# A change to a kernel

A Trainium2 kernel in Tile for eight cores. Each change is traced through the code before it is run; then its result is given, and at the end why.

## The inputs

From the reference program:

~~~python
D_MODEL = 1024
BATCH = 1
SEQ = 2048
DEPTH = 1
DEC_BATCH = 1
DEC_SEQ = 256
PAST_LEN = 128
D_PLE = 256
CHUNK = 64
N_DIR = 2
EPS = 1e-6
GLA_HEADS = 4
GLA_KEY = D_MODEL // 2
GLA_VAL = D_MODEL
GLA_DK = GLA_KEY // GLA_HEADS
GLA_DV = GLA_VAL // GLA_HEADS
GLA_RANK = 16
GLA_TAU = 16.0
SSD_WIDTH = D_MODEL
SSD_HEADDIM = 64
SSD_HEADS = SSD_WIDTH // SSD_HEADDIM
SSD_GROUPS = 4
SSD_HPG = SSD_HEADS // SSD_GROUPS
SSD_STATE = 128
SSD_CONV = 5
SSD_XBC = SSD_WIDTH + 2 * SSD_GROUPS * SSD_STATE
MIX_WIDTH = GLA_VAL + SSD_WIDTH
SPLIT_SIZES = (GLA_KEY, GLA_KEY, GLA_VAL, GLA_VAL, N_DIR * GLA_RANK,
               SSD_WIDTH, SSD_XBC, N_DIR * SSD_HEADS)
IN_WIDTH = (2 * GLA_KEY + 2 * GLA_VAL + N_DIR * GLA_RANK
            + SSD_WIDTH + SSD_XBC + N_DIR * SSD_HEADS)
kernel_name = "hybrid_gla_ssd_parallel_encoder"
_drawn_inputs = setup_float32
def setup_float32(seed: int = 0) -> dict:
    key = jax.random.key(0)
    ks = jax.random.split(key, 24)
    nrm = jax.random.normal
    f32 = jnp.float32
    dt0 = jnp.exp(jax.random.uniform(ks[12], (DEPTH, N_DIR, SSD_HEADS), f32,
                                     float(np.log(1e-3)), float(np.log(1e-1))))
    return {
        "x_prompt": nrm(ks[0], (BATCH, SEQ, D_MODEL), f32),
        "x_sample": nrm(ks[1], (DEC_BATCH, DEC_SEQ, D_MODEL), f32),
        "p_prompt": nrm(ks[2], (DEPTH, BATCH, SEQ, D_PLE), f32),
        "p_sample": nrm(ks[3], (DEPTH, DEC_BATCH, DEC_SEQ, D_PLE), f32),
        "norm_g": 1.0 + 0.02 * nrm(ks[4], (DEPTH, D_MODEL), f32),
        "w_in": nrm(ks[5], (DEPTH, D_MODEL, IN_WIDTH), f32) * D_MODEL ** -0.5,
        "w_gla_gate": nrm(ks[6], (DEPTH, N_DIR, GLA_RANK, GLA_KEY), f32) * GLA_RANK ** -0.5,
        "b_gla_gate": 0.1 * nrm(ks[7], (DEPTH, N_DIR, GLA_KEY), f32),
        "gla_onorm_g": 1.0 + 0.02 * nrm(ks[8], (DEPTH, GLA_DV), f32),
        "conv_w": nrm(ks[9], (DEPTH, SSD_CONV, SSD_XBC), f32) * SSD_CONV ** -0.5,
        "conv_b": 0.02 * nrm(ks[10], (DEPTH, SSD_XBC), f32),
        "dt_bias": dt0 + jnp.log(-jnp.expm1(-dt0)),
        "a_log": jnp.log(jax.random.uniform(ks[11], (DEPTH, N_DIR, SSD_HEADS), f32, 1.0, 16.0)),
        "d_skip": 1.0 + 0.1 * nrm(ks[13], (DEPTH, SSD_HEADS), f32),
        "ssd_norm_g": 1.0 + 0.02 * nrm(ks[14], (DEPTH, SSD_WIDTH), f32),
        "w_out": nrm(ks[15], (DEPTH, MIX_WIDTH, D_MODEL), f32) * MIX_WIDTH ** -0.5,
        "w_ple_gate": nrm(ks[16], (DEPTH, D_MODEL, D_MODEL), f32) * D_MODEL ** -0.5,
        "w_ple_proj": nrm(ks[17], (DEPTH, D_PLE, D_MODEL), f32) * D_PLE ** -0.5,
        "ple_norm_g": 1.0 + 0.02 * nrm(ks[18], (DEPTH, D_MODEL), f32),
        "final_norm_g": 1.0 + 0.02 * nrm(ks[19], (D_MODEL,), f32),
    }
def setup_float32(seed=0):
    import zlib
    import numpy as np
    out = dict(_drawn_inputs(seed))
    spreads = {}
    factors = {'norm_g': 2.942,
     'b_gla_gate': 4.23,
     'gla_onorm_g': 23.759,
     'conv_b': 20.976,
     'ssd_norm_g': 42.888,
     'ple_norm_g': 200.0,
     'final_norm_g': 22.763,
     'd_skip': 63.655}
    for name, (base, spread) in spreads.items():
        noise = np.random.default_rng([zlib.crc32(name.encode()), seed]).standard_normal(out[name].shape)
        drawn = base * np.exp(spread * noise) if base else spread * noise
        out[name] = __import__('jax').numpy.asarray(drawn.astype(out[name].dtype))
    for name, factor in factors.items():
        out[name] = (out[name] * factor).astype(out[name].dtype)
    return out
def setup_inputs():
    return {k: jnp.asarray(v).astype(jnp.bfloat16) for k, v in setup_float32(0).items()}
~~~

## The kernel

This version passes the check below. Parts that the changes do not touch are left out, as marked.

~~~python
import contextlib
import numpy as np
import ml_dtypes
import concourse.bass as bass
from concourse import mybir
from concourse.expressions import smax, smin
from concourse.replica_groups import get_cc_xor_peer_info
BF = mybir.dt.bfloat16
F32 = mybir.dt.float32
AF = mybir.ActivationFunctionType
ALU = mybir.AluOpType
EPS = 1e-6
NT = 288
CH = [(0, 32), (32, 128), (160, 128)]
# ... lines 15 to 17 left out
def _consts():
# ... lines 19 to 34 left out
    for T in (32, 128):
        mid = T // 2
        p, q = np.arange(T)[:, None], np.arange(T)[None, :]
        one = np.ones((T, 1))
# ... lines 39 to 56 left out
    return t.astype(ml_dtypes.bfloat16)
def _weave(*streams):
    live = [[g, n] for g, n in streams]
    while live:
        for s in list(live):
            for _ in range(s[1]):
# ... lines 63 to 79 stand in the diff
        cp = es.enter_context(tc.tile_pool(name="const", bufs=1))
        ap = es.enter_context(tc.tile_pool(name="act", bufs=1))
        pp = es.enter_context(tc.tile_pool(name="ps", bufs=5, space=bass.MemoryType.PSUM))
        tp = es.enter_context(tc.tile_pool(name="tmp", bufs=2))
        wst = es.enter_context(tc.tile_pool(name="wst", bufs=4))
# ... lines 85 to 90 stand in the diff
            if tag is None:
                turn[0] += 1
                return "py" if turn[0] % 5 in (1, 3) and turn[0] < 10000 else "ps"
            return tag
        def psum(tag=None):
            tag = bank(tag)
            return pp.tile([128, 512], F32, name="ps", tag=tag, bufs=nb[tag])
        def psum16(tag=None):
            tag = bank(tag)
            return pp.tile([128, 1024], BF, name="psb", tag=tag, bufs=nb[tag])
# ... lines 101 to 106 left out
        xpr, xsm = ins["x_prompt"][0], ins["x_sample"][0]
        ppr, psm = ins["p_prompt"][0, 0], ins["p_sample"][0, 0]
        base = pid * 288
        mrow = smin(base + 32, 1792)
        S_.preload_act_table_set("softplus")
# ... lines 112 to 127 left out
        def C(name, rows, w, c0=0):
            return cst[0:rows, co[name] + c0 : co[name] + c0 + w]
# ... lines 130 to 137 left out
        for nm, n in (("norm_g", 8), ("gla_onorm_g", 2), ("ssd_norm_g", 8), ("ple_norm_g", 8)):
            nc.gpsimd.dma_start(out=prm[r0 : r0 + n, 128:256], in_=ins[nm][0].rearrange("(t p) -> t p", p=128))
# ... lines 140 to 142 left out
        gw, gb = ins["w_gla_gate"][0], ins["b_gla_gate"][0]
        for d in range(2):
            nc.sync.dma_start(out=wg[d * 16 : d * 16 + 16, d * 512 : d * 512 + 512], in_=gw[d])
        nc.sync.dma_start(out=wg[32:33, :], in_=gb.rearrange("d k -> (d k)").unsqueeze(0))
        dtb = cp.tile([128, 32], BF, name="dtb")
        nc.sync.dma_start(out=dtb[:], in_=ins["dt_bias"][0].rearrange("d h -> (d h)").partition_broadcast(128))
        alg = cp.tile([128, 32], BF, name="alg")
        dsk = cp.tile([2, 8], BF, name="dsk")
        gd = cp.tile([128, 8, 128], BF, name="gd")
        def late_params(first):
            q = [
                nc.gpsimd.dma_start(out=alg[:], in_=ins["a_log"][0].rearrange("d h -> (d h)").partition_broadcast(128)),
                nc.gpsimd.dma_start(out=prm[0:80, 0:128], in_=ins["conv_w"][0].rearrange("k (t p) -> (k t) p", p=128)),
                nc.gpsimd.dma_start(out=prm[80:96, 0:128], in_=ins["conv_b"][0].rearrange("(t p) -> t p", p=128)),
                nc.gpsimd.dma_start(out=ps_[0][0:32, :], in_=ppr[bass.ds(base, 32), :]),
                nc.gpsimd.dma_start(out=prm[96:104, 0:128], in_=ins["final_norm_g"][:].rearrange("(t p) -> t p", p=128)),
            ]
            with nc.allow_non_contiguous_dma("16 values"):
                q.append(nc.gpsimd.dma_start(out=dsk[:], in_=ins["d_skip"][0].rearrange("(t h) -> h t", h=2)))
            for i in q:
                after(i, first)
        ones = cp.tile([128, 128], BF, name="ones")
# ... lines 165 to 172 stand in the diff
            return w
        wk = wload(512)
        wv = [wload(1024), wload(1536)]
        uT = ap.tile([128, 8, 292], BF, name="uT", tag="uT")
        uTp = ap.tile([128, 8, 296], BF, name="uTp", tag="s1")
        sq3 = cp.tile([128, 3], F32, name="sq3")
# ... lines 179 to 182 left out
        for t in (1, 2, 0):
            n = xs[t].shape[0]
            jk = tp.tile([128, 1024], BF, name="jk", tag="t2k", bufs=6)
            S_.activation(out=jk[0:n, :], in_=xs[t][:], func=AF.Square, accum_out=sq3[0:n, t : t + 1])
        V.tensor_scalar(out=rms[:], in0=sq3[:], scalar1=1.0 / 1024, scalar2=EPS, op0=ALU.mult, op1=ALU.add)
        late_params(G.tensor_tensor(out=rms[:], in0=rms[:], in1=mh[:, 0:3], op=ALU.pow))
        V.tensor_copy(rhb[:], rms[:])
        V.tensor_tensor(out=rlo[:], in0=rms[:], in1=rhb[:], op=ALU.subtract)
        dm = []
        for t in (0, 1, 2):
            n = xs[t].shape[0]
# ... lines 194 to 200 stand in the diff
        V.tensor_copy(flf[:], sel[:, 36:37])
        prT = cp.tile([128, 256], F32, name="prT")
        pt = psum16()
        PE.transpose(pt[:, 0:128], prm[:, 128:256], C("id", 128, 128))
        V.tensor_copy(prT[:, 128:256], pt[:, 0:128])
        cwT = lambda k, t: prT[:, k * 16 + t : k * 16 + t + 1]
        cbT = lambda t: prT[:, 80 + t : 81 + t]
        ngT = lambda k: prT[:, 128 + k : 129 + k]
        goT = lambda k: prT[:, 136 + k : 137 + k]
        gsT = lambda k: prT[:, 138 + k : 139 + k]
        gpT = lambda k: prT[:, 146 + k : 147 + k]
        for k in range(8):
            ps = psum()
            kc = slice(k * 128, k * 128 + 128)
            for i in range(2):
                PE.matmul(ps[:, 32:160], lhsT=x1[:, kc], rhs=dm[1][i][:, 0:128], start=(i == 0), stop=(i == 1))
            for i in range(2):
                PE.matmul(ps[:, 160:288], lhsT=x2[:, kc], rhs=dm[2][i][:, 0:128], start=(i == 0), stop=(i == 1))
            for a, b, f in ((0, 32, 0), (288, 292, 32)):
                for i in range(2):
                    PE.matmul(ps[:, a:b], lhsT=x0[0:36, kc], rhs=dm[0][i][0:36, f : f + b - a], start=(i == 0), stop=(i == 1))
            if k % 2 == 0:
                V.tensor_scalar(out=uT[:, k, :], in0=ps[:, 0:292], scalar1=ngT(k), scalar2=None, op0=ALU.mult)
            else:
                S_.activation(out=uT[:, k, :], in_=ps[:, 0:292], func=AF.Copy, scale=ngT(k))
        def rinv(ps, n, name, dep=None):
            r = tp.tile([128, NT], F32, name=name, tag="rinv")
            for i in (
                S_.activation(out=r[:], in_=ps[:, 0:NT], func=AF.Ln, scale=1.0 / n, bias=EPS),
                S_.activation(out=r[:], in_=r[:], func=AF.Exp, scale=-0.5),
            ):
                if dep is not None:
                    after(i, dep)
            return r
# ... lines 235 to 243 left out
        ps = projT(wsm, 0, M=32)
# ... lines 245 to 248 left out
        ed = [big[:, a : a + 8 * NT].rearrange("p (t n) -> p t n", t=8) for a in (3072, 5376)]
# ... lines 250 to 254 left out
        for c, (o, T) in enumerate(CH):
# ... lines 256 to 267 left out
        for c, (o, T) in enumerate(CH):
            V.scalar_tensor_tensor(out=af[0:T, c, :], in0=dt[0:T, c, :], scalar=-1.0, in1=Am[0:T, :], op0=ALU.mult, op1=ALU.mult)
            V.tensor_copy(ab[0:T, c, :], af[0:T, c, :])
        for dst, src, n in ((2, 0, 32), (38, 32, 256), (0, 288, 2), (294, 290, 2)):
            V.tensor_copy(uTp[:, :, dst : dst + n], uT[:, :, src : src + n])
        for dst, src in ((34, 32), (36, 30)):
# ... lines 274 to 281 left out
        Ee = [ap.tile([32, 512], BF, name="E0"), e12[:, 0:2048], e12[:, 2048:4096]]
# ... lines 283 to 295 left out
        def gate_stream():
            for h in range(4):
                for d in range(2):
                    nm = "fb"[d]
                    ps = psum()
                    for c, (o, T) in enumerate(CH):
                        l = sp[0:T, c, d * 512 + h * 128 : d * 512 + h * 128 + 128]
                        PE.matmul(ps[:, o : o + T], lhsT=l, rhs=C("c%s%d" % (nm, T), T, T), start=True, stop=True)
                        PE.matmul(ps[:, NT + 3 * c : NT + 3 * c + 3], lhsT=l, rhs=C("x%s%d" % (nm, T), T, 3), start=True, stop=True)
                    after(S_.activation(out=kf[:, d, h, :], in_=ps[:, 0:NT], func=AF.Exp, scale=-1.0), ea)
                    S_.activation(out=qf[:, d, h, :], in_=ps[:, 0:NT], func=AF.Exp)
                    S_.activation(out=ex[:, d, h, :], in_=ps[:, NT : NT + 9], func=AF.Exp)
                yield
            V.tensor_scalar(out=ex[:, 0, :, 1:3], in0=ex[:, 0, :, 1:3], scalar1=flag, scalar2=None, op0=ALU.mult)
            V.tensor_scalar(out=ex[:, 1, :, 4:6], in0=ex[:, 1, :, 4:6], scalar1=flag, scalar2=None, op0=ALU.mult)
        def decay_stream():
            for c, (o, T) in enumerate(CH):
                ps = psum()
                PE.matmul(ps[0:T, 0:16], lhsT=C("gt", T, T), rhs=ab[0:T, c, 0:16], start=True, stop=True)
                PE.matmul(ps[0:T, 16:32], lhsT=C("lt", T, T), rhs=ab[0:T, c, 16:32], start=True, stop=True)
                PE.matmul(ps[:, 32:64], lhsT=ones[0:T, :], rhs=ab[0:T, c, :], start=True, stop=True)
                S_.activation(out=tail[0:T, c, :], in_=ps[0:T, 0:32], func=AF.Exp)
                S_.activation(out=Ds[:, c, :], in_=ps[:, 32:64], func=AF.Exp)
            for q, m_ in ((tail, 32), (Ds, 128)):
                V.tensor_scalar(out=q[0:m_, 0, 0:16], in0=q[0:m_, 0, 0:16], scalar1=flf[0:m_, 0:1], scalar2=None, op0=ALU.mult)
                V.tensor_scalar(out=q[:, 1, 16:32], in0=q[:, 1, 16:32], scalar1=flag, scalar2=None, op0=ALU.mult)
            for c, (o, T) in enumerate(CH):
                V.tensor_tensor(out=dtt[0:T, c, :], in0=tail[0:T, c, :], in1=dt[0:T, c, :], op=ALU.mult)
            yield
            for g in range(4):
                for c, (o, T) in enumerate(CH):
# ... lines 327 to 334 stand in the diff
                        PE.matmul(oc, lhsT=la[0:T, 0:T], rhs=C("le", T, T), start=True, stop=False)
                        PE.matmul(oc, lhsT=lb[0:T, 0:T], rhs=C("ge", T, T), start=False, stop=True)
                    S_.activation(out=Ee[c][:, g * 4 * T : (g + 1) * 4 * T], in_=pe_[0:T, 0 : 4 * T], func=AF.Exp)
                    yield
        _weave((gate_stream(), 1), (kv_stream(), 1), (decay_stream(), 1))
        for d in range(2):
            abx = []
            for c, (o, T) in enumerate(CH):
                a_ = tp.tile([128, 1024], BF, name="abx", tag="t2k", bufs=6)
                G.tensor_copy(a_[0:T, :].rearrange("p (h e) -> p h e", e=64), ab[0:T, c, d * 16 : d * 16 + 16].unsqueeze(2).to_broadcast([T, 16, 64]))
                abx.append(a_)
            for t in range(8):
                ps = psum()
                for c, (o, T) in enumerate(CH):
                    PE.matmul(ps[:, o : o + T], lhsT=abx[c][0:T, t * 128 : t * 128 + 128], rhs=C("le" if d == 0 else "ge", T, T), start=True, stop=True)
                S_.activation(out=ed[d][:, t, :], in_=ps[:, 0:NT], func=AF.Exp)
        de = ap.tile([128, 4, 8], F32, name="de")
        V.tensor_scalar(out=de[:, 0, :], in0=ed[0][:, :, 31], scalar1=flag, scalar2=None, op0=ALU.mult)
        V.tensor_tensor(out=de[:, 1, :], in0=ed[0][:, :, 159], in1=de[:, 0, :], op=ALU.mult)
        V.tensor_copy(de[:, 2, :], ed[1][:, :, 160])
        V.scalar_tensor_tensor(out=de[:, 3, :], in0=ed[1][:, :, 32], scalar=flag, in1=de[:, 2, :], op0=ALU.mult, op1=ALU.mult)
        pt = psum16()
        PE.transpose(pt[:, 0:128], prm[:, 0:128], C("id", 128, 128))
        V.tensor_copy(prT[:, 0:128], pt[:, 0:128])
        for m in range(8):
            G.tensor_scalar(out=gd[:, m, :], in0=C("id", 128, 128), scalar1=prT[:, 96 + m : 97 + m], scalar2=None, op0=ALU.mult)
        pd = psum()
        PE.matmul(pd[:, 0:8], lhsT=C("ind", 2, 128), rhs=dsk[:], start=True, stop=True)
        dT = cp.tile([128, 8], F32, name="dT")
        V.tensor_copy(dT[:], pd[:, 0:8])
        xcT = ap.tile([128, 8, NT], BF, name="xcT")
        BT = ap.tile([128, 4, NT], BF, name="BT")
        CT = ap.tile([128, 4, NT], BF, name="CT")
# ... lines 368 to 372 left out
        tt = V.tensor_tensor
# ... lines 374 to 376 left out
        def state(nm):
            return stp.tile([128, 2, 1024], BF, name=nm, tag=nm, bufs=1)
        def conv_stream():
            for gi in range(4):
                w = wload(4128 + gi * 512)
                for j in range(4):
                    t = gi * 4 + j
                    dg = tp.tile([128, 5, 128], BF, name="dg", tag="dg", bufs=2)
                    for k in range(5):
# ... lines 386 to 392 stand in the diff
                        PE.matmul(ps2[:, 0:292], lhsT=dg[:, k, :], rhs=xr[:, k : k + 292], start=(k == 0), stop=(k == 4))
                    dst = xcT[:, t, :] if t < 8 else (BT[:, t - 8, :] if t < 12 else CT[:, t - 12, :])
                    S_.activation(out=dst[:, 0:32], in_=ps2[:, 0:32], func=AF.Silu, bias=cbT(t))
                    S_.activation(out=dst[:, 32:288], in_=ps2[:, 36:292], func=AF.Silu, bias=cbT(t))
                    yield
# ... lines 398 to 400 left out
        def gla_state_stream():
            for c, (o, T) in enumerate(CH):
                kn = tp.tile([128, 1024], BF, name="kn", tag="t2k", bufs=6)
                pt = psum16()
                for d in range(2):
                    for h in range(4):
                        j = d * 512 + h * 128
                        PE.transpose(pt[0:T, j : j + 128], kf[:, d, h, o : o + T], C("id", 128, 128))
                V.tensor_copy(kn[0:T, :], pt[0:T, :])
                yield
                for h in range(4):
                    ps = psum()
# ... lines 413 to 443 left out
        def a2a(dst, src):
            with tc.collective(replica_groups=GROUPS, shared_outs=[dst[:]], sems=1) as cc:
                (recv,) = cc.sems
                inc = cc.remote_dma_broadcast_einops(dst[:], src[:], remote_sem=recv, rearrange="R p S f -> S p R f")
                cc.wait_inc(recv, inc, acquire=[dst[:]])
# ... lines 449 to 453 left out
        H = [state("H%d" % c) for c in range(3)]
        VWs = H[1]
# ... lines 456 to 467 left out
        def ssd_state_stream():
            for c, (o, T) in enumerate(CH):
                pt = psum16()
# ... lines 471 to 480 left out
                pt = psum16()
# ... lines 482 to 507 left out
        zg = ap.tile([128, 8, NT], BF, name="zg", tag="s2")
        zs = ap.tile([128, 8, NT], BF, name="zs", tag="s3")
# ... lines 510 to 517 left out
        def z_stream():
            for j, (col, zt) in enumerate(((2048, zg), (2560, zg), (3104, zs), (3616, zs))):
                w = wload(col)
                for i in range(4):
                    ps = projT(w, i * 128)
                    silus.append(S_.activation(out=zt[:, (j % 2) * 4 + i, :], in_=ps[:, 0:NT], func=AF.Silu))
                    yield
        def glaG():
            rbf = ap.tile([128, 8, 2], F32, name="rbfG")
            tt(out=rbf[:], in0=rbG[:, :, 256:258], in1=rbG[:, :, 258:260], op=ALU.add)
# ... lines 528 to 537 left out
        _weave((q_stream(), 1), (ssd_state_stream(), 1))
        rb2G = glaG()
        rbS = xp.tile([128, 8, 264], BF, name="rbS", tag="rcvS")
        a2a(rbS, sbS)
        yi = xcT
        dD = [tp.tile([128, 4, 128], BF, name="dD%d" % i, tag="dg", bufs=2) for i in range(2)]
# ... lines 544 to 592 stand in the diff
            for c, (o, T) in enumerate(CH):
                pa, pb = psum(), psum()
                for h in range(4):
                    for d, pq in ((0, pa), (1, pb)):
                        PE.matmul(pq[0:T, h * T : h * T + T], lhsT=kf[:, d, h, o : o + T], rhs=qf[:, d, h, o : o + T], start=True, stop=True)
                S_.copy(out=at[0:T, c, 0 : 4 * T], in_=pa[0:T, 0 : 4 * T])
                r3 = lambda a: a.rearrange("p (h i) -> p h i", h=4)
                V.copy_predicated(
                    out=r3(at[0:T, c, 0 : 4 * T]),
                    mask=C("gt", T, T).bitcast(mybir.dt.uint16).unsqueeze(1).to_broadcast([T, 4, T]),
                    data=r3(pb[0:T, 0 : 4 * T]),
                )
                for d in range(2):
                    for h in range(4):
                        V.tensor_scalar(out=qf[:, d, h, o : o + T], in0=qf[:, d, h, o : o + T], scalar1=ex[:, d, h, 3 * c : 3 * c + 1], scalar2=None, op0=ALU.mult)
                        sc = ((None, Dg(0, 0, h), cg[:, 0, h : h + 1]), (cg[:, 2, h : h + 1], Dg(2, 1, h), None))[d][c]
                        if sc is None:
# ... lines 610 to 612 left out
                yield
        gate = []
        def ssdG():
            rbf = ap.tile([128, 8, 4], F32, name="rbfS")
            tt(out=rbf[:], in0=rbS[:, :, 256:260], in1=rbS[:, :, 260:264], op=ALU.add)
# ... lines 618 to 620 left out
            for st in range(7):
                r, q = 7 - st, 6 - st
                t_ = tp.tile([128, 128], BF, name="pm", tag="pm")
                G.tensor_tensor(out=t_[:, 0:64], in0=ob[:, r, 192:256], in1=rbf[:, r, 3:4].to_broadcast([128, 64]), op=ALU.mult)
                G.tensor_tensor(out=ob[:, q, 192:256], in0=t_[:, 0:64], in1=rbS[:, r, 192:256], op=ALU.add)
# ... lines 626 to 628 left out
                gate.append(stt(ob[:, q, 128:192], ob[:, r, 128:192], rbf[:, r, 2:3], rbS[:, r, 128:192]))
            rb2 = xp.tile([128, 8, 256], BF, name="rb2S", tag="rcvS")
            a2a(rb2, ob)
            return rb2
        def gla_out_stream():
            def finish(h, po, sqs, tag):
                pn = psum(tag)
                for b in range(2):
# ... lines 637 to 648 stand in the diff
                    local = ([(VWg[:, 1, vc], 1)], [(St[0][:, 0, vc], 0), (St[2][:, 1, vc], 1)], [(VWg[:, 0, vc], 0)])
                    for c, (o, T) in enumerate(CH):
                        dst = po[b][:, o : o + T]
                        PE.matmul(dst, lhsT=v[0:T, c, vc], rhs=at[0:T, c, h * T : h * T + T], start=(c == 0), stop=False)
                        for st_, d in local[c]:
                            PE.matmul(dst, lhsT=st_, rhs=qf[:, d, h, o : o + T], start=False, stop=False)
                sqs = []
# ... lines 656 to 670 stand in the diff
            pT = tp.tile([128, 1024], BF, name="pT", tag="t2k", bufs=6)
            pt = psum16("pj")
            for k in range(2):
                for c, (o, T) in enumerate(CH):
# ... lines 675 to 691 stand in the diff
            yield
        wov = ins["w_out"][0].rearrange("(k p) n -> p k n", p=128)
        wgv = ins["w_ple_gate"][0].rearrange("(k p) n -> p k n", p=128)
        wo = []
        hp = ap.tile([128, 8, NT], F32, name="hp", tag="s5")
        def wo_load():
            for m in range(4):
                w = wst.tile([128, 16, 256], BF, name="wo", tag="w")
                nc.sync.dma_start(out=w[:], in_=wov[:, :, m * 256 : m * 256 + 256])
                wo.append(w)
        def o_stream():
            for m in range(8):
                mc = slice(m * 128, m * 128 + 128)
                oc = slice((m % 2) * 128, (m % 2) * 128 + 128)
                ps = psum("pj")
                for k in range(8):
                    PE.matmul(ps[:, 0:NT], lhsT=wo[m // 2][:, k, oc], rhs=zg[:, k, :], start=(k == 0), stop=False)
                for c, (o, T) in enumerate(CH):
                    n = xs[c].shape[0]
                    rs = sel[0:36, 0:32] if c == 0 else C("id", 128, 128)
                    PE.matmul(ps[:, o : o + T], lhsT=xs[c][0:n, mc], rhs=rs, start=False, stop=(c == 2))
                S_.copy(out=hp[:, m, :], in_=ps[:, 0:NT])
                yield
        turn[0] = 10000
        en = ap.tile([128, 8, NT], BF, name="en")
        loc = ssd_local_stream()
        att = gla_att_stream()
        for _ in att:
# ... lines 720 to 725 stand in the diff
            after(lnexp, i)
# ... lines 727 to 759 stand in the diff
        ala, alb = [outp.tile([128, 8, 1024], BF, name="al%d" % i) for i in range(2)]
        alc = ap.tile([128, 8, 1024], BF, name="alc", tag="big")
        NG = 8
# ... lines 763 to 773 stand in the diff
            oc = slice((m % 2) * 128, (m % 2) * 128 + 128)
            if ks[0] == 0:
# ... lines 776 to 782 stand in the diff
            tt(out=yr[:, 0:T], in0=ps[:, 0:T], in1=rry[:, oc_], op=ALU.mult)
            (V if i or m % 2 else G).tensor_tensor(out=hT[:, m, oc_], in0=yr[:, 0:T], in1=hp[:, m, oc_], op=ALU.add)
        def gate_step(i, m):
            o, T, al = pieces[i]
            oc_ = slice(o, o + T)
# ... lines 788 to 795 stand in the diff
            S_.activation(out=sq8[:, m, 0:T], in_=hf[:, m, oc_], func=AF.Square)
        def turn_step(i, m):
            o, T, al = pieces[i]
            if m == 0:
# ... lines 800 to 807 stand in the diff
        sq8 = outp.tile([128, 8, 192], BF, name="sq8")
        def send_part(q, pt, pq, o, T, al):
            sf = tp.tile([128, 2], F32, name="sf", tag="sf")
            V.tensor_scalar(out=sf[0:T, 1:2], in0=pq[0:T, :], scalar1=1.0 / 1024, scalar2=EPS, op0=ALU.mult, op1=ALU.add)
            G.tensor_tensor(out=sf[0:T, 0:1], in0=sf[0:T, 1:2], in1=mh[0:T, 0:1], op=ALU.pow)
            my = tp.tile([128, 1024], BF, name="my", tag="t2k", bufs=6)
            S_.activation(out=my[0:T, 0:512], in_=pt[0][0:T, :], func=AF.Copy, scale=sf[0:T, 0:1])
            V.tensor_scalar(out=my[0:T, 512:1024], in0=pt[1][0:T, :], scalar1=sf[0:T, 0:1], scalar2=None, op0=ALU.mult)
            for arm in tc.SwitchCoreId([mybir.EngineType.Pool, mybir.EngineType.SP], n=128):
# ... lines 817 to 825 left out
                for g in (1, 7, 4, 5, 6, 2, 3):
                    a, b = g, g + 1
                    cc.wait_inc(cc.sems[q * NG + g], sum(bin(p.peer_dma_mask).count("1") for p in peers[a:b]), acquire=[al[0:T, a:b]])
                    if g < 7:
                        nc.sync.dma_start(out=o0[g * 288 + o : g * 288 + o + T, :], in_=al[0:T, g, :])
                        continue
                    n = max(0, min(32 - o, T))
                    if n:
# ... lines 834 to 841 stand in the diff
            y_step(0, m)
        late = []
        for i in range(3):
            if i < 2:
                for m in range(3):
                    y_step(i + 1, m)
            for m in range(8):
                gate_step(i, m)
                late.append(m)
                if m >= 3:
                    turn_step(i, late.pop(0))
            for m in range(3, 8 if i < 2 else 0):
                y_step(i + 1, m)
                if late:
                    turn_step(i, late.pop(0))
            while late:
                turn_step(i, late.pop(0))
~~~

## The check

Each version is built for the chip and then run in the instruction-level simulator with its race detector on. The run must end, and the outputs must be finite and agree with the reference within bounds. A version can fail by a data race, a semaphore race, a deadlock, NaN or inf, wrong values, a read of memory that it has not written, or a refusal by the build. The simulator fills memory that was never written with NaN and refuses most reads of bytes that still belong to an earlier tile. Tile gives a tile its slot at its first write; tiles of one tag take their slots in the order in which the code first writes them, while other ready work may be reordered; a deadlock over slots is found when the kernel is built.

## Change 1, to the kernel above

~~~diff
--- before.py
+++ after.py
@@ -63,17 +63,36 @@
                 if next(s[0], "end") == "end":
                     live.remove(s)
                     break
-def _mix(main, side, n):
+def _mix(main, side, n, other=None, every=1):
+    i = 0
     while next(main, "end") != "end":
         for _ in range(n):
             next(side, None)
+        i += 1
+        if other and i % every == 0:
+            next(other, None)
+class _Ordered:
+    def __init__(self, engine, after):
+        self.engine, self.after, self.prev, self.on = engine, after, None, False
+    def start(self):
+        self.on = True
+    def _keep(self, i):
+        if self.on:
+            if self.prev is not None:
+                self.after(i, self.prev)
+            self.prev = i
+        return i
+    def matmul(self, *a, **k):
+        return self._keep(self.engine.matmul(*a, **k))
+    def transpose(self, *a, **k):
+        return self._keep(self.engine.transpose(*a, **k))
 def kernel(tc, ins, outs):
     nc = tc.nc
     pid = nc.partition_id()
     cnp, co, ncol = _consts()
     cdr = nc.inline_tensor(cnp, name="kconst")
     fdr = nc.inline_tensor(_sel(), name="kflags")
-    V, S_, G, PE = nc.vector, nc.scalar, nc.gpsimd, nc.tensor
+    V, S_, G = nc.vector, nc.scalar, nc.gpsimd
     w_in = ins["w_in"][0].rearrange("(k p) n -> p k n", p=128)
     es = contextlib.ExitStack()
     with es:
@@ -85,6 +104,9 @@
         ss_ = contextlib.ExitStack()
         xp = ss_.enter_context(tc.tile_pool(name="xch", bufs=1))
         stp = ss_.enter_context(tc.tile_pool(name="stp", bufs=4))
+        def after(a, b):
+            tc.add_manual_dep(a.ins, b.ins.name, mybir.DependencyInfo(mybir.DependencyClass.NoSync, mybir.DependencyReason.DATA))
+        PE = _Ordered(nc.tensor, after)
         nb = {"pj": 3, "ps": 3, "py": 2}
         turn = [0]
         def bank(tag):
@@ -165,8 +187,6 @@
         V.memset(ones[:], 1.0)
         flf = cp.tile([128, 1], F32, name="flf")
         flag = flf[:, 0:1]
-        def after(a, b):
-            tc.add_manual_dep(a.ins, b.ins.name, mybir.DependencyInfo(mybir.DependencyClass.NoSync, mybir.DependencyReason.DATA))
         def wload(col, n=512):
             w = wst.tile([128, 8, 512], BF, name="w", tag="w")
             nc.sync.dma_start(out=w[:, :, 0:n], in_=w_in[:, :, col : col + n])
@@ -194,7 +214,7 @@
             i_ = sel[0:36, 0:36] if t == 0 else C("id", 128, 128)
             pair = []
             for s in (rms, rlo):
-                m_ = tp.tile([128, 128], BF, name="dm", tag="m1", bufs=12)
+                m_ = tp.tile([128, 128], BF, name="dm", tag="m1", bufs=10)
                 V.tensor_scalar(out=m_[0:n, 0:n], in0=i_, scalar1=s[0:n, t : t + 1], scalar2=None, op0=ALU.mult)
                 pair.append(m_)
             dm.append(pair)
@@ -327,8 +347,8 @@
                     pe_ = psum()
                     for hh in range(4):
                         h = g * 4 + hh
-                        la = tp.tile([128, 128], BF, name="la", tag="m1", bufs=12)
-                        lb = tp.tile([128, 128], BF, name="lb", tag="m1", bufs=12)
+                        la = tp.tile([128, 128], BF, name="la", tag="m1", bufs=10)
+                        lb = tp.tile([128, 128], BF, name="lb", tag="m1", bufs=10)
                         V.tensor_scalar(out=la[0:T, 0:T], in0=C("gt", T, T), scalar1=af[0:T, c, h : h + 1], scalar2=None, op0=ALU.mult)
                         V.tensor_scalar(out=lb[0:T, 0:T], in0=C("lt", T, T), scalar1=af[0:T, c, 16 + h : 17 + h], scalar2=None, op0=ALU.mult)
                         oc = pe_[0:T, hh * T : hh * T + T]
@@ -386,7 +406,7 @@
                         if k < 5:
                             V.tensor_scalar(out=dg[:, k, :], in0=C("id", 128, 128), scalar1=cwT(k, t), scalar2=None, op0=ALU.mult)
                     ps = projT(w, j * 128, pad=True)
-                    xr = tp.tile([128, 296], BF, name="xr", tag="h5", bufs=6)
+                    xr = tp.tile([128, 296], BF, name="xr", tag="h5", bufs=7)
                     S_.copy(out=xr[:], in_=ps[:, 0:296])
                     ps2 = psum("pj")
                     for k in range(5):
@@ -544,49 +564,67 @@
         for t in range(8):
             S_.activation(out=dD[t // 4][:, t % 4, :], in_=C("id", 128, 128), func=AF.Copy, scale=dT[:, t : t + 1])
         def ssd_local_stream():
-            for g in range(4):
-                py = [psum("py"), psum("py")]
-                for j in range(2):
-                    PE.matmul(py[j][:, 0:NT], lhsT=dD[g // 2][:, (2 * g + j) % 4, :], rhs=xcT[:, 2 * g + j, :], start=True, stop=False)
-                for c, (o, T) in enumerate(CH):
-                    ps = psum()
-                    PE.matmul(ps[0:T, 0:T], lhsT=BT[:, g, o : o + T], rhs=CT[:, g, o : o + T], start=True, stop=True)
-                    cbf = tp.tile([128, 128], BF, name="cbf", tag="m1", bufs=12)
-                    cbb = tp.tile([128, 128], BF, name="cbb", tag="m1", bufs=12)
-                    after(tt(out=cbf[0:T, 0:T], in0=ps[0:T, 0:T], in1=C("le", T, T), op=ALU.mult), gate[-1])
-                    tt(out=cbb[0:T, 0:T], in0=ps[0:T, 0:T], in1=C("gt", T, T), op=ALU.mult)
-                    Tm = []
-                    r4 = lambda a: a.rearrange("p (h i) -> p h i", h=4)
-                    for d, cbx in ((0, cbf), (1, cbb)):
-                        t_ = tp.tile([128, 512], BF, name="T%d" % d, tag="T%d" % d)
-                        V.tensor_tensor(out=r4(t_[0:T, 0 : 4 * T]), in0=r4(Ee[c][:, g * 4 * T : (g + 1) * 4 * T]), in1=cbx[0:T, 0:T].unsqueeze(1).to_broadcast([T, 4, T]), op=ALU.mult)
-                        Tm.append(t_)
+            pys = {}
+            def scores(g, c):
+                o, T = CH[c]
+                ps = psum("ps")
+                PE.matmul(ps[0:T, 0:T], lhsT=BT[:, g, o : o + T], rhs=CT[:, g, o : o + T], start=True, stop=True)
+                cbf = tp.tile([128, 128], BF, name="cbf", tag="m1", bufs=10)
+                cbb = tp.tile([128, 128], BF, name="cbb", tag="m1", bufs=10)
+                after(tt(out=cbf[0:T, 0:T], in0=ps[0:T, 0:T], in1=C("le", T, T), op=ALU.mult), gate[-1])
+                tt(out=cbb[0:T, 0:T], in0=ps[0:T, 0:T], in1=C("gt", T, T), op=ALU.mult)
+                Tm = []
+                r4 = lambda a: a.rearrange("p (h i) -> p h i", h=4)
+                for d, cbx in ((0, cbf), (1, cbb)):
+                    t_ = tp.tile([128, 512], BF, name="T%d" % d, tag="T%d" % d)
+                    V.tensor_tensor(out=r4(t_[0:T, 0 : 4 * T]), in0=r4(Ee[c][:, g * 4 * T : (g + 1) * 4 * T]), in1=cbx[0:T, 0:T].unsqueeze(1).to_broadcast([T, 4, T]), op=ALU.mult)
+                    Tm.append(t_)
+                def back():
+                    if c == 0:
+                        pys[g] = [psum("py"), psum("py")]
+                        for j in range(2):
+                            PE.matmul(pys[g][j][:, 0:NT], lhsT=dD[g // 2][:, (2 * g + j) % 4, :], rhs=xcT[:, 2 * g + j, :], start=True, stop=False)
                     for hh in range(4):
                         h = g * 4 + hh
-                        dst = py[hh // 2][(hh % 2) * 64 : (hh % 2) * 64 + 64, o : o + T]
+                        dst = pys[g][hh // 2][(hh % 2) * 64 : (hh % 2) * 64 + 64, o : o + T]
                         for d, xd in ((0, xf), (1, xb)):
                             PE.matmul(dst, lhsT=xd[0:T, c, h * 64 : h * 64 + 64], rhs=Tm[d][0:T, hh * T : hh * T + T], start=False, stop=False)
-                    yield
-                for j in range(2):
-                    t = 2 * g + j
-                    tc_ = slice(t * 128, t * 128 + 128)
-                    ps = psum()
-                    pr = psum()
-                    for (pq, Hx, c) in ((ps, H[0][:, 0, tc_], 1), (ps, VWs[:, 0, tc_], 2), (pr, VWs[:, 1, tc_], 0), (pr, H[2][:, 1, tc_], 1)):
-                        o, T = CH[c]
-                        PE.matmul(pq[:, o : o + T], lhsT=Hx, rhs=CT[:, g, o : o + T], start=True, stop=True)
-                    for pq, d, a, b in ((ps, 0, 32, 288), (pr, 1, 0, 160)):
-                        t_ = tp.tile([128, NT], BF, name="zt", tag="h5", bufs=6)
-                        tt(out=t_[:, a:b], in0=pq[:, a:b], in1=ed[d][:, t, a:b], op=ALU.mult)
-                        PE.matmul(py[j][:, a:b], lhsT=C("id", 128, 128), rhs=t_[:, a:b], start=False, stop=(d == 1))
-                    S_.copy(out=yi[:, t, :], in_=py[j][:, 0:NT])
+                return back
+            def between(g, j):
+                t = 2 * g + j
+                tc_ = slice(t * 128, t * 128 + 128)
+                ps = psum("ps")
+                pr = psum("ps")
+                for pq, Hx, c in ((ps, H[0][:, 0, tc_], 1), (ps, VWs[:, 0, tc_], 2), (pr, VWs[:, 1, tc_], 0), (pr, H[2][:, 1, tc_], 1)):
+                    o, T = CH[c]
+                    PE.matmul(pq[:, o : o + T], lhsT=Hx, rhs=CT[:, g, o : o + T], start=True, stop=True)
+                parts = []
+                for pq, d, a, b in ((ps, 0, 32, 288), (pr, 1, 0, 160)):
+                    t_ = tp.tile([128, NT], BF, name="zt", tag="h5", bufs=7)
+                    tt(out=t_[:, a:b], in0=pq[:, a:b], in1=ed[d][:, t, a:b], op=ALU.mult)
+                    parts.append((d, t_, a, b))
+                def back():
+                    py = pys[g][j]
+                    for d, t_, a, b in parts:
+                        PE.matmul(py[:, a:b], lhsT=C("id", 128, 128), rhs=t_[:, a:b], start=False, stop=(d == 1))
+                    S_.copy(out=yi[:, t, :], in_=py[:, 0:NT])
                     for d, c, i in ((0, 1, 0), (0, 2, 1), (1, 1, 2), (1, 0, 3)):
                         o, T = CH[c]
                         if d == 0:
                             S_.activation(out=ed[d][:, t, o : o + T], in_=ed[d][:, t, o : o + T], func=AF.Copy, scale=de[:, i, t : t + 1])
                         else:
                             G.tensor_scalar(out=ed[d][:, t, o : o + T], in0=ed[d][:, t, o : o + T], scalar1=de[:, i, t : t + 1], scalar2=None, op0=ALU.mult)
+                return back
+            back = None
+            for g in range(4):
+                for front in [lambda c=c: scores(g, c) for c in range(3)] + [lambda j=j: between(g, j) for j in range(2)]:
+                    nxt = front()
+                    if back:
+                        back()
+                    back = nxt
                     yield
+            back()
+            yield
         at = ap.tile([128, 3, 512], BF, name="at", tag="s7")
         qc = ap.tile([128, 2, 4, NT], BF, name="qc", tag="s1")
         def gla_att_stream():
@@ -637,12 +675,13 @@
                     PE.matmul(pn[:, 0:NT], lhsT=ones[:], rhs=sqs[b][:], start=(b == 0), stop=(b == 1))
                 rr = rinv(pn, 256, "ro", lnexp)
                 for b in range(2):
-                    t_ = tp.tile([128, NT], BF, name="ot", tag="h5", bufs=6)
-                    after(V.scalar_tensor_tensor(out=t_[:], in0=po[b][:, 0:NT], scalar=goT(b), in1=rr[:], op0=ALU.mult, op1=ALU.mult), gate[-1])
-                    tt(out=zg[:, 2 * h + b, :], in0=t_[:], in1=zg[:, 2 * h + b, :], op=ALU.mult)
-            prev = None
+                    z_ = zg[:, 2 * h + b, :]
+                    after(V.scalar_tensor_tensor(out=z_, in0=po[b][:, 0:NT], scalar=goT(b), in1=z_, op0=ALU.mult, op1=ALU.mult), gate[-1])
+                for b in range(2):
+                    z_ = zg[:, 2 * h + b, :]
+                    tt(out=z_, in0=z_, in1=rr[:], op=ALU.mult)
             for h in range(4):
-                tag = ("pj", "ps")[h % 2]
+                tag = "pj"
                 po = [psum(tag), psum(tag)]
                 for b in range(2):
                     vc = slice(h * 256 + b * 128, h * 256 + b * 128 + 128)
@@ -656,15 +695,12 @@
                 for b in range(2):
                     for d in range(2):
                         PE.matmul(po[b][:, 0:NT], lhsT=rb2G[:, 2 * h + b, d * 128 : d * 128 + 128], rhs=qc[:, d, h, :], start=False, stop=(d == 1))
-                    sq = tp.tile([128, NT], BF, name="sq", tag="h5", bufs=6)
+                    sq = tp.tile([128, NT], BF, name="sq", tag="h5", bufs=7)
                     S_.activation(out=sq[:], in_=po[b][:, 0:NT], func=AF.Square)
                     sqs.append(sq)
-                if prev:
-                    finish(*prev)
-                prev = (h, po, sqs, tag)
-                yield
-            finish(*prev)
-            yield
+                yield
+                finish(h, po, sqs, tag)
+                yield
         def ple_stream():
             wpp = ap.tile([128, 2, 1024], BF, name="wpp", tag="s9")
             nc.sync.dma_start(out=wpp[:], in_=ins["w_ple_proj"][0].rearrange("(k p) n -> p k n", p=128))
@@ -675,17 +711,18 @@
                     PE.transpose(pt[:, k * NT + o : k * NT + o + T], ps_[c][0:T, k * 128 : k * 128 + 128], C("id", T, T))
             V.tensor_copy(pT[:, 0 : 2 * NT], pt[:, 0 : 2 * NT])
             yield
-            pnn = psum()
+            esq = ap.tile([128, 8, NT], BF, name="esq", tag="uT")
             for m in range(8):
                 ps = psum("pj")
                 for k in range(2):
                     PE.matmul(ps[:, 0:NT], lhsT=wpp[:, k, m * 128 : m * 128 + 128], rhs=pT[:, k * NT : k * NT + NT], start=(k == 0), stop=(k == 1))
                 S_.activation(out=en[:, m, :], in_=ps[:, 0:NT], func=AF.Copy, scale=gpT(m))
-                sq = tp.tile([128, NT], BF, name="sq", tag="h5", bufs=6)
-                S_.activation(out=sq[:], in_=ps[:, 0:NT], func=AF.Square)
-                PE.matmul(pnn[:, 0:NT], lhsT=ones[:], rhs=sq[:], start=(m == 0), stop=(m == 7))
+                S_.activation(out=esq[:, m, :], in_=ps[:, 0:NT], func=AF.Square)
                 if m % 2:
                     yield
+            pnn = psum("pj")
+            for m in range(8):
+                PE.matmul(pnn[:, 0:NT], lhsT=ones[:], rhs=esq[:, m, :], start=(m == 0), stop=(m == 7))
             rr = rinv(pnn, 1024, "re", lnexp)
             for m in range(8):
                 G.tensor_tensor(out=en[:, m, :], in0=en[:, m, :], in1=rr[:], op=ALU.mult)
@@ -720,6 +757,7 @@
             next(zst)
             next(zst)
         rb2S = ssdG()
+        PE.start()
         _mix(zst, loc, 1)
         lnexp = S_.preload_act_table_set("natural_log_exp_and_others")
         for i in silus:
@@ -727,33 +765,27 @@
         wo_load()
         ost = o_stream()
         wpl = ple_stream()
-        _mix(gla_out_stream(), loc, 1)
+        _mix(gla_out_stream(), loc, 1, wpl, 2)
         def ssd_out_stream():
             for t in range(8):
                 g = t // 2
                 for d in range(2):
                     ps = psum(("ps", "pj")[d])
                     PE.matmul(ps[:, 0:NT], lhsT=rb2S[:, t, d * 128 : d * 128 + 128], rhs=CT[:, g, :], start=True, stop=True)
-                    t_ = tp.tile([128, NT], BF, name="zt", tag="h5", bufs=6)
+                    t_ = tp.tile([128, NT], BF, name="zt", tag="h5", bufs=7)
                     tt(out=t_[:], in0=ps[:, 0:NT], in1=ed[d][:, t, :], op=ALU.mult)
                     tt(out=yi[:, t, :], in0=t_[:], in1=yi[:, t, :], op=ALU.add)
                 tt(out=yi[:, t, :], in0=yi[:, t, :], in1=zs[:, t, :], op=ALU.mult)
                 S_.activation(out=zs[:, t, :], in_=yi[:, t, :], func=AF.Copy, scale=gsT(t))
                 S_.activation(out=yi[:, t, :], in_=yi[:, t, :], func=AF.Square)
                 yield
-            pn = psum("py")
-            for t in range(8):
-                PE.matmul(pn[:, 0:NT], lhsT=ones[:], rhs=yi[:, t, :], start=(t == 0), stop=(t == 7))
-            last.append(rinv(pn, 1024, "ry", lnexp))
         wpg = [ap.tile([128, 8, 512], BF, name="wpg%d" % m, tag=("s6", "e12")[m]) for m in range(2)]
         for m in range(2):
             nc.sync.dma_start(out=wpg[m][:], in_=wgv[:, :, m * 512 : m * 512 + 512])
-        last = []
-        _weave((wpl, 1), (loc, 1), (ost, 1), (ssd_out_stream(), 1))
+        _weave((loc, 1), (ost, 1), (wpl, 1), (ssd_out_stream(), 1))
         turn[0] = 0
         ss_.close()
         outp = es.enter_context(tc.tile_pool(name="outp", bufs=1))
-        rry = last[-1]
         hT = ap.tile([128, 8, NT], BF, name="hT", tag="uT")
         hf = ap.tile([128, 8, NT], BF, name="hf", tag="s9")
         o0, o1 = outs[0][0], outs[1][0]
@@ -763,11 +795,6 @@
         pieces = ((0, 104, ala), (104, 104, alb), (208, 80, alc))
         areas = [al[0:T] for _, T, al in pieces]
         cc = es.enter_context(tc.collective(replica_groups=GROUPS, shared_outs=areas, sems=NG * len(areas)))
-        prev = []
-        def chain(i):
-            if prev:
-                after(i, prev.pop())
-            prev.append(i)
         def y_step(i, m, ks=range(8)):
             o, T, al = pieces[i]
             oc_ = slice(o, o + T)
@@ -776,7 +803,7 @@
                 bank_of["y", i, m] = psum("ps")
             ps = bank_of["y", i, m]
             for k in ks:
-                chain(PE.matmul(ps[:, 0:T], lhsT=wo[m // 2][:, k + 8, oc], rhs=zs[:, k, oc_], start=(k == 0), stop=(k == 7)))
+                PE.matmul(ps[:, 0:T], lhsT=wo[m // 2][:, k + 8, oc], rhs=zs[:, k, oc_], start=(k == 0), stop=(k == 7))
             if ks[-1] != 7:
                 return
             yr = outp.tile([128, 192], F32, name="yr", tag="yr", bufs=4)
@@ -788,8 +815,8 @@
             oc = slice((m % 4) * 128, (m % 4) * 128 + 128)
             ps = psum("pj")
             for k in range(8):
-                chain(PE.matmul(ps[:, 0:T], lhsT=wpg[m // 4][:, k, oc], rhs=hT[:, k, oc_], start=(k == 0), stop=(k == 7)))
-            sg = tp.tile([128, NT], BF, name="sg", tag="h5", bufs=6)
+                PE.matmul(ps[:, 0:T], lhsT=wpg[m // 4][:, k, oc], rhs=hT[:, k, oc_], start=(k == 0), stop=(k == 7))
+            sg = tp.tile([128, NT], BF, name="sg", tag="h5", bufs=7)
             S_.activation(out=sg[:, 0:T], in_=ps[:, 0:T], func=AF.Sigmoid)
             tt(out=sg[:, 0:T], in0=sg[:, 0:T], in1=en[:, m, oc_], op=ALU.mult)
             tt(out=hf[:, m, oc_], in0=sg[:, 0:T], in1=hT[:, m, oc_], op=ALU.add)
@@ -800,8 +827,8 @@
                 bank_of["t", i] = [psum("py"), psum("py"), psum("ps")]
             pa, pb, pq = bank_of["t", i]
             pt = pa if m < 4 else pb
-            chain(PE.matmul(pt[0:T, (m % 4) * 128 : (m % 4) * 128 + 128], lhsT=hf[:, m, o : o + T], rhs=gd[:, m, :], start=True, stop=True))
-            chain(PE.matmul(pq[0:T, 0:1], lhsT=sq8[:, m, 0:T], rhs=ones[:, 0:1], start=(m == 0), stop=(m == 7)))
+            PE.matmul(pt[0:T, (m % 4) * 128 : (m % 4) * 128 + 128], lhsT=hf[:, m, o : o + T], rhs=gd[:, m, :], start=True, stop=True)
+            PE.matmul(pq[0:T, 0:1], lhsT=sq8[:, m, 0:T], rhs=ones[:, 0:1], start=(m == 0), stop=(m == 7))
             if m == 7:
                 send_part(i, (pa, pb), pq[:, 0:1], o, T, al)
         bank_of = {}
@@ -834,8 +861,13 @@
                         nc.sync.dma_start(out=o0[2016 + o : 2016 + o + n, :], in_=al[0:n, 7, :])
                     if n < T:
                         nc.sync.dma_start(out=o1[o + n - 32 : o + T - 32, :], in_=al[n:T, 7, :])
-        for m in range(3):
-            y_step(0, m, range(7))
+        pn = psum("py")
+        for t in range(8):
+            if t == 7:
+                for m in range(3):
+                    y_step(0, m, range(7))
+            PE.matmul(pn[:, 0:NT], lhsT=ones[:], rhs=yi[:, t, :], start=(t == 0), stop=(t == 7))
+        rry = rinv(pn, 1024, "ry", lnexp)
         for m in range(3):
             y_step(0, m, (7,))
         for m in range(3, 8):
~~~

### Trace

1. The hunks in order.
   - `_mix` gains `other`/`every`. A new `_Ordered` wraps the tensor engine and, once started, orders each matmul or transpose after the one before.
   - `PE` moves inside the `with`, and `after` moves up within it.
   - Tag `m1` goes from 12 to 10 slots and `h5` from 6 to 7.
   - `ssd_local_stream` is split into fronts and delayed backs; its tags are `ps`, `py`, `m1`, `T0`/`T1`, `h5`.
   - `finish` works in place on `zg` and runs one yield later in the same head. `po` and `pn` are always `pj`.
   - `ple_stream` keeps its squares in `esq`, tag `uT`, and takes `pnn` from `pj`.
   - `PE.start()` follows `ssdG()`. `wpl` advances inside the gla mix. The weave order changes.
   - `chain` goes. The SSD norm (`pn`, `rry`) moves next to the first `y_step` calls.

2. Names. `late_params` and `rinv` use `after`, which now exists earlier. Printed uses of `PE` are `matmul` and `transpose` only, and both are wrapped. The removed `chain` already passed matmul results to `after`, so they carry `.ins`. Both ends of each edge are on one engine, so NoSync is enough for an order; data semaphores are still derived by access. `PE.on` is False until `start`, so earlier code is unaffected.

3. `rry` was `last[-1]` and is now assigned after `y_step` is defined. Does a call read it too early? `y_step(0, m, range(7))` returns at `if ks[-1] != 7: return`, before `rry[:, oc_]`. The calls with `(7,)` come after `rry = rinv(pn, 1024, "ry", lnexp)`. Closed.

4. Space. `m1` loses 2 x 256 = 512 bytes. `h5` gains one slot of its largest tile, `xr`: 296 x 2 = 592 bytes, or 608 if rounded to 32. Growth is under 100 bytes. `esq` needs 8 x 288 x 2 = 4608 bytes in tag `uT`, whose first tile is 8 x 292 x 2 = 4672, so it adds nothing. PSUM stays 3 + 3 + 2 = 8 banks.

5. `m1` with 10 slots. `dm` makes 6 tiles, `la`/`lb` 8 per group and chunk, `cbf`/`cbb` 2 per front. `la`/`lb` are freed by matmuls in code order, and the scores tiles by vector work. None of these needs more than 8 at once. Closed.

6. The fixed tensor order makes a slot cycle the main question: does any matmul wait for a slot whose last reader is a later matmul? Trips of `loc`:
   - Trip 1: front `scores(0,0)`, no back.
   - Trip 2: front `scores(0,1)`, then the back of `scores(0,0)`, which takes both `py`.
   - Trip 4: front `between(0,0)`, back of `scores(0,2)`.
   - Trip 5: front `between(0,1)`, back of `between(0,0)`.
   - Trip 6: front `scores(1,0)`, back of `between(0,1)`, whose copy frees the second `py`.
   - Trip 7: the back of `scores(1,0)` takes both `py` again.

   So `py` is freed in code order before it is retaken.

7. `T0`/`T1` have 2 slots, the pool default. Front c and front c+1 hold one each, and back c frees the first before front c+2 writes. Exactly two suffice. Closed.

8. `ps` has 3 slots. `between(g,1)` takes two while those of `between(g,0)` may be live. Those are freed by `tt(out=t_[:, a:b], in0=pq...)`, vector work that needs only `h5` and `ed`. No later matmul is involved. Closed.

9. `h5` has 7 slots. The worst point in the gla mix is 2 `sq` before `finish`, 2 `zt` from `between(g,0)` and 2 from `between(g,1)`, which is 6. The back of `between(g,0)` runs in that same trip, and `finish` then frees the `sq` pair. Fits.

10. Trip counts. `z_stream` yields 16. Each printed attention yield, three of them, takes two, leaving 10. The first mix gives `loc` 10 trips, groups 0 and 1. The gla mix yields 8 times, giving `loc` through `scores(3,2)`, and `wpl` advances on yields 2, 4, 6, 8. The weave then runs `between(3,0)` with the back of `scores(3,2)`, next `between(3,1)`, then the final back. `ssd_out_stream` reaches t=6 on weave round 7, after `yi[:, 6]` was copied and `ed` rescaled in round 2. The t=7 data is ready from round 3. Every rescale precedes its read in code, so Tile sees the true dependence.

11. `pj` has 3 slots. One head holds two `po` plus `pn`. `wpl` moves only after `finish`, so its `pt` waits for one of the three, such as `po[0]`, freed by the first `scalar_tensor_tensor` in `finish`. That instruction needs `po`, `zg` and the order after `gate[-1]`. The gate op belongs to `ssdG()`, before `PE.start()`, so it waits on no later matmul. `pn` is freed by the Ln after `lnexp`, which follows the Silus of `zst`, all earlier in code. In the weave each `pj` is freed by ScalarE or VectorE. Closed.

12. `finish` operands: `in0=po[b]` is the only PSUM input, and `z_` is in SBUF as `in1` and `out`. The Trainium skill's PSUM page allows one PSUM tensor input per VectorE instruction. The in-place write has identical access patterns, and the second op has two SBUF inputs starting at partition 0. The product is po·g·z·rr, with one bf16 rounding between, as before. Values agree.

13. `esq` in tag `uT`: who still reads `uT`? The last printed projection from it is `z_stream`, exhausted by `_mix(zst, loc, 1)` before `wpl` first runs. `hT` takes the tag later; `esq` is last read by the `pnn` matmuls in the weave. All 8 rows of `esq` are written before that loop. Closed on the printed lines.

14. `wpp` in tag `s9` is now needed by a matmul in the middle of the gla mix. If the earlier holder of `s9` were read by a later gla or `loc` matmul, the fixed order would close a cycle. The deciding allocation of that earlier holder is left out. The printed gla readers show `zg` in `s2`, `at` in `s7`, `qc` in `s1`; nothing printed places a late reader in `s9`. Likewise `hp` in `s5` is written by `ost`, which now follows `loc` in the weave, so the last `scores` back precedes it.

15. End section. `pn` takes one `py`; both were freed by the `yi` copies. Seven norm matmuls, then three seven-step groups in three `ps` banks, then norm t=7, then k=7 for each. Each open group has its own bank, so no start flag clears another's bits. `turn_step` later needs both `py`; `pn` is freed by the Ln. `ry` is the last `rinv` tile, so no later tile of that tag waits for its slot. `yi` and `zs` lie in `ap`, untouched by `ss_.close()`.

16. `scores` opens `py` with the `dD` matmuls over all 288 columns, `start=True`, before any partial add. The order inside each bank matches the old one. `S_.copy(out=yi[:, t, :]...)` overwrites `xcT` after its `dD` read. Closed.

17. Weighing: no printed line gives a race, unwritten read or wrong value. The riskiest new access is the tensor order against slots, chiefly `psum16("pj")` in `wpl`; it closes because `finish` has already emitted the `scalar_tensor_tensor` reads that free `po`. The residual doubt is the unseen holder of `s9`, which would be a deadlock at build. The forecast is a pass.

Verdict before the run: it passes the check (chance of passing: 80 in 100).

### Result

The version passed the check.

## Why change 1 passed

A near version deadlocked:

~~~text
concourse.bass_interp.DeadlockException: Deadlock detected!
Tile wpg0_2519 (needed by I-2521, InstDMACopy from kernel.py::784) is waiting for a slot of tag 's6' of pool 'act' (bufs=1); all of that tag's slots are held by xb_1560.
Tile hp_1791 (needed by I-2552, InstTensorCopy from kernel.py::750) is waiting for a slot of tag 's5' of pool 'act' (bufs=1); all of that tag's slots are held by xf_1559.
Tile ps_2671 (needed by I-2672, InstMatmult from kernel.py::82) is waiting for a slot of tag 'pj' of pool 'ps' (bufs=3); all of that tag's slots are held by ps_2540, ps_2599, ps_2656.
[cut]
~~~

From that version to this one (the hunks that bear on the fault; 11 others are left out):

~~~diff
--- before.py
+++ after.py
@@ -672,10 +676,11 @@
                 rr = rinv(pn, 256, "ro", lnexp)
                 for b in range(2):
-                    t_ = tp.tile([128, NT], BF, name="ot", tag="h5", bufs=6)
-                    after(V.scalar_tensor_tensor(out=t_[:], in0=po[b][:, 0:NT], scalar=goT(b), in1=rr[:], op0=ALU.mult, op1=ALU.mult), gate[-1])
-                    tt(out=zg[:, 2 * h + b, :], in0=t_[:], in1=zg[:, 2 * h + b, :], op=ALU.mult)
-            prev = None
+                    z_ = zg[:, 2 * h + b, :]
+                    after(V.scalar_tensor_tensor(out=z_, in0=po[b][:, 0:NT], scalar=goT(b), in1=z_, op0=ALU.mult, op1=ALU.mult), gate[-1])
+                for b in range(2):
+                    z_ = zg[:, 2 * h + b, :]
+                    tt(out=z_, in0=z_, in1=rr[:], op=ALU.mult)
             for h in range(4):
-                tag = ("pj", "ps")[h % 2]
+                tag = "pj"
                 po = [psum(tag), psum(tag)]
                 for b in range(2):
@@ -691,13 +696,10 @@
                     for d in range(2):
                         PE.matmul(po[b][:, 0:NT], lhsT=rb2G[:, 2 * h + b, d * 128 : d * 128 + 128], rhs=qc[:, d, h, :], start=False, stop=(d == 1))
-                    sq = tp.tile([128, NT], BF, name="sq", tag="h5", bufs=6)
+                    sq = tp.tile([128, NT], BF, name="sq", tag="h5", bufs=7)
                     S_.activation(out=sq[:], in_=po[b][:, 0:NT], func=AF.Square)
                     sqs.append(sq)
-                if prev:
-                    finish(*prev)
-                prev = (h, po, sqs, tag)
-                yield
-            finish(*prev)
-            yield
+                yield
+                finish(h, po, sqs, tag)
+                yield
         def ple_stream():
             wpp = ap.tile([128, 2, 1024], BF, name="wpp", tag="s9")
~~~

The fragile place is `hp`, whose tag `s5` was still held by `xf`, and `wpg0`, whose tag `s6` was held by `xb`. Both are read by the `scores` backs. Once `PE.start()` fixes tensor order, those backs must come before the first matmul that needs a `pj` slot back from an `o_stream` copy into `hp`.

The near version's `gla_out_stream` yielded five times, so `loc` entered the weave after 10 + 5 = 15 trips with all of group 3 left. Its last `xf` read, in the back of `scores(3,2)`, came in round 4. The `hp` copy I-2552 waited for `xf`. Tile `ps_2540` followed by 8 + 3 matmuls makes that copy 2552, so `ps_2540` is `o_stream`'s m = 0. `ps_2599` and `ps_2656` are likely m = 1 and 2. In round 3 the matmul I-2672, likely `wpl`'s m = 2, needed a fourth `pj` ahead of that back in the chain.

Here `yield`, `finish(h, po, sqs, tag)`, `yield` give eight trips. `loc` enters after 18, and because `loc` stands first in `_weave`, round 1 issues the last `scores` back before `o_stream`. The original kernel also yielded five times, but no tensor chain covered these matmuls.

The rule comes from the code and the message: under a fixed tensor order, a matmul must not depend, through a slot, on a reader later in that order.

On a chip. No chip run of this version is shown, and a pass in the simulator leaves that open.

The trace in hindsight. Steps 10 and 14 decide it: 10 + 8 = 18 trips, then the back of `scores(3,2)` in weave round 1, ahead of `hp` in `s5`. The near run shows that order failing at 15 trips. Step 14's own reason is too weak alone: `ost` already followed `loc` in the original weave, and only the 18 trips of step 10 put the last `scores` back ahead of the first `hp` copy. Step 17 nevertheless ranked `psum16("pj")` first; the near run failed at `s5`, with `pj` only completing the cycle. Step 14 rested on left-out allocations for `s9`, and could not see which tiles held `s5`; the message names `xf` there and `xb` in `s6`. Step 13 rested on printed projections only. The pass settles that no slot deadlock arises from `s9` or `uT`, and that the slot counts of steps 5, 7, 8, 9 and 11 suffice for this build.

To carry over. When a change fixes the order of tensor instructions across woven generators, count each generator's yields and check that the last reader of every tile whose tag is reused comes before the matmuls that depend on the new tile's slot.
